# A change to a kernel

A Trainium2 kernel in raw Bass. Each change is traced through the code before it is run; then its result is given, and at the end why.

## The inputs

From the reference program:

~~~python
D_MODEL = 1024
BATCH = 1
SEQ = 256
DEPTH = 1
A_HEADS = 8
A_HEAD_DIM = 64
A_WIDTH = A_HEADS * A_HEAD_DIM
MOBA_BLOCK = 256
MOBA_TOPK = 3
MOBA_Q_CHUNK = 32
B_HEADS = 8
B_NOPE = 64
B_ROPE = 32
B_V = 64
B_WIDTH = B_HEADS * B_V
Q_LORA = 256
KV_LORA = 128
MLA_Q_BLOCK = 128
PEER_HEADS = 8
PEER_NKEYS = 128
PEER_EXPERTS = PEER_NKEYS * PEER_NKEYS
PEER_HALF = 128
PEER_QDIM = 2 * PEER_HALF
PEER_TOPK = 16
PEER_TOKEN_CHUNK = 128
ROPE_THETA = 10000.0
RMS_EPS = 1e-6
IN_WIDTHS = (A_WIDTH, A_WIDTH, A_WIDTH, Q_LORA, KV_LORA, B_ROPE, D_MODEL, D_MODEL)
IN_TOTAL = 3 * A_WIDTH + Q_LORA + KV_LORA + B_ROPE + 2 * D_MODEL
DEPTH_2 = 2
PLE_DIM = 256
N_EVEN = (DEPTH_2 + 1) // 2
N_ODD = DEPTH_2 // 2
A_WIDTH_2 = D_MODEL // 2
A_GROUPS = 4
A_GROUP_DIM = A_WIDTH_2 // A_GROUPS
A_CHUNK = 128
B_HEADS_2 = 4
B_HEAD_DIM = (D_MODEL // 2) // B_HEADS_2
B_WIDTH_2 = B_HEADS_2 * B_HEAD_DIM
B_CONV = 4
B_CHUNK = 64
C_HEADS = 8
C_HEAD_DIM = D_MODEL // (2 * C_HEADS)
Q_BLOCK = 128
def setup_inputs(seed=0):
    out = dict(first_inputs(seed))
    for name, value in second_inputs(seed + 1).items():
        if name != "x":
            out[name + "_2"] = value
    return out
def setup_inputs(seed=0):
    import zlib
    import numpy as np
    out = dict(_drawn_inputs(seed))
    spreads = {}
    factors = {'mix_norm_g': 7.725,
     'q_norm_g': 8.0,
     'kv_norm_g': 8.0,
     'ffn_norm_g': 26.08,
     'gmlp_v_gain_2': 3.643,
     'gdn_a_log_2': 3.092,
     'attn_q_gain_2': 2.991,
     'attn_k_gain_2': 3.301,
     'diff_lambda_2': 5.582,
     'ln_ple_2': 5.002}
    for name, (base, spread) in spreads.items():
        noise = np.random.default_rng([zlib.crc32(name.encode()), seed]).standard_normal(out[name].shape)
        drawn = base * np.exp(spread * noise) if base else spread * noise
        out[name] = __import__('jax').numpy.asarray(drawn.astype(out[name].dtype))
    for name, factor in factors.items():
        out[name] = (out[name] * factor).astype(out[name].dtype)
    return out
~~~

## The kernel

This version passes the check below. Parts that the changes do not touch are left out, as marked.

~~~python
from contextlib import ExitStack
import math
import numpy as np
import concourse.bass as bass
from concourse import mybir
F32 = mybir.dt.float32
F32R = mybir.dt.float32r
BF16 = mybir.dt.bfloat16
FP16 = mybir.dt.float16
U32 = mybir.dt.uint32
I32 = mybir.dt.int32
ACT = mybir.ActivationFunctionType
ALU = mybir.AluOpType
AX_X = mybir.AxisListType.X
P = 128
# ... lines 16 to 26 left out
PE_H, NKEYS, TOPK = 8, 128, 16
# ... lines 28 to 31 left out
GATE = 2.0 ** 15
TURN = [6.28125, 0.00193500518798828125, 2 * math.pi - 6.28125 - 0.00193500518798828125]
D_FF = 4 * D
PLE = 256
LAM_INIT = 0.8 - 0.6 * math.exp(-0.3)
RING = 4
AHEAD = 3
# ... lines 39 to 62 left out
def chunk_plan():
    plan, first = [], {}
    def rows(name, src, blocks, c0, width):
        first[name] = len(plan)
        plan.extend((src, "row", k, c0, width) for k in blocks)
    def cols(name, src, blocks):
        first[name] = len(plan)
# ... lines 70 to 88 left out
    for layer in range(2):
        if layer:
# ... lines 91 to 95 left out
            first["out_o"] = len(plan)
            plan.extend(("w_out_o", "pair", b, 512 * n, D) for n, b in OUT_ORDER)
        first[f"mlp{layer}"] = len(plan)
        for f in range(D_FF // P + 1):
            if f < D_FF // P:
                plan.append((f"w_mlp1_{layer}", "col", f, 0, D))
# ... lines 102 to 105 left out
    return plan, first
PLAN, FIRST = chunk_plan()
GROUPS = ["qk", "vc", "ga", "qup", "kvup", "br_a", "br_b", "wout", "v", "zba", "uv", "out_e",
          "mlp0", "gate0", "ple0", "q1", "k1", "mlp1", "gate1", "ple1"]
U0, V0 = FIRST["u"], FIRST["v"]
HALF = NKEYS // 2
QUAD = 4
BETWEEN = 2180
# ... lines 114 to 119 stand in the diff
LOOPS.update({FIRST[f"mlp{n}"] + MLP_SKIP: MLP_ROUNDS for n in range(2)})
SOLVE = [
    ("a", "kbT", "kT", -1), ("aT", "kT", "kbT", -1),
    ("N2", "N1T", "N1", 1), ("N2T", "N1", "N1T", 1),
    ("Y+", "YT", "N2", 2), ("YT+", "N2", "YT", 2),
# ... lines 125 to 141 left out
    for name, count in signals:
# ... lines 143 to 173 left out
def program(nc, ins, out):
    ctx = ExitStack()
    with ctx:
        base = -(-nc.sbuf_base // 32) * 32
        def at(name, offset, shape, dtype=F32):
            return nc.alloc_sbuf_tensor_at(name, shape, dtype, offset=base + offset)
        sems = {}
        def sem(name):
            name = SHARED.get(name, (name, 0))[0]
            if name not in sems:
                sems[name] = ctx.enter_context(nc.semaphore(name))
            return sems[name]
        def upto(name, value):
            return value + SHARED.get(name, (name, 0))[1]
        KB = 1024
        BIG, HT, MISC = 48 * KB, 176 * KB, 192 * KB
        w_raw = at("w_raw", 0, [P, RING, 1024])
        w_hi = at("w_hi", 16 * KB, [P, RING, 1024], F32R)
        w_lo = at("w_lo", 32 * KB, [P, RING, 1024], F32R)
# ... lines 193 to 247 left out
        def big(name, kb, shape, dtype=F32):
            assert kb * KB + 4 * int(np.prod(shape[1:])) <= 128 * KB, name
            return at(name, BIG + int(kb * KB), shape, dtype)
# ... lines 251 to 275 left out
        sums = big("sums", 119.625, [P, 16, 2])
# ... lines 277 to 279 left out
        act_e = big("act_e", 0, [P, NKEYS, SEQ])
        QPT = big("QPT", 64, [P, 16, SEQ])
        KST = big("KST", 80, [P, 16, NKEYS])
        SC = big("SC", 88, [P, NT, 16, NKEYS])
# ... lines 284 to 290 left out
        tk_pf = big("tk_pf", 115, [P, 2, NT, PE_H, TOPK])
        tk_c = big("tk_c", 117, [P, 256])
        tk_sel = big("tk_sel", 118, [P, 2, NT, PE_H, TOPK])
        tk_e = big("tk_e", 96, [P, PE_H, TOPK, TOPK])
        W_hi = at("W_hi", HT, [P, 4, SEQ], F32R)
# ... lines 296 to 301 stand in the diff
        RB = big("RB", 119, [P, SEQ])
        QKVF = big("QKVF", 9, [P, 12, SEQ])
        UV = big("UV", 21, [P, NT, D])
        Z = big("Z", 29, [P, NT, 512])
        Qt = big("Qt", 33, [P, NT, G_H, P])
# ... lines 307 to 362 left out
        acc = [ctx.enter_context(nc.psum_tensor(f"acc{i}", [P, 512], F32)) for i in range(4)]
        col = [ctx.enter_context(nc.psum_tensor(f"col{i}", [P, 512], F32)) for i in range(2)]
        mb = [ctx.enter_context(nc.psum_tensor(f"mb{i}", [P, 512], F32)) for i in range(2)]
# ... lines 366 to 428 left out
        def used(eng, j, i=0):
            eng.wait_ge(sem(f"used{j % RING}"), upto(f"used{j % RING}", j // RING + i + 1))
        @block.sync
        def _(sp):
            sp.dma_start(X[:, 0, :], x_dram[:, 0, :]).then_inc(sem("x0_in"), 16)
            sp.dma_start(cols[:, :], ins["cols"]).then_inc(sem("cols_in"), 16)
            def load(j, src=None, i=0):
                s = j % RING
                use = j // RING + i
                if j >= RING:
                    sp.wait_ge(sem(f"hi{s}"), upto(f"hi{s}", use))
                    sp.wait_ge(sem(f"lo{s}"), upto(f"lo{s}", use))
                width = PLAN[j][4]
                dst = w_raw[:, s, 0:width]
                if PLAN[j][1] == "pair":
                    dst = dst.rearrange("p (k c) -> p k c", k=2)
                sp.dma_start(dst, src_of(j) if src is None else src).then_inc(sem(f"raw{s}"), 16)
            j = 0
            while j < len(PLAN):
                if j == RING:
                    sp.dma_start(pos_i[:, :], ins["positions"]).then_inc(sem("pos_in"), 16)
                    sp.dma_start(rows_f[:, :], ins["freqs"].to_broadcast([P, N_FREQ])).then_inc(
                        sem("freq_in"), 16)
                if j == FIRST["query"] + 5:
                    sp.wait_ge(sem("ev_wout"), upto("ev_wout", 4))
                    sp.dma_start(KST[:, :, :], ins["sub_keys"]).then_inc(sem("keys_in"), 16)
                if j == FIRST["query"] + 8:
                    sp.wait_ge(sem("ev_wout"), upto("ev_wout", 4))
# ... lines 457 to 476 stand in the diff
                j += 1
            for b in range(4):
                t, c = b // 2, slice((b % 2) * 512, (b % 2 + 1) * 512)
                sp.wait_ge(sem("x_ple1"), upto("x_ple1", b + 1))
                sp.dma_start(out_dram[:, t, c], X[:, t, c]).then_inc(sem("stored"), 16)
            sp.wait_ge(sem("stored"), 64)
            sp.wait_ge(sem("x_spilled"), 16)
        @block.tensor
        def _(pe):
            mm = nc.tensor.matmul
            def hi_in(j, i=0):
                pe.wait_ge(sem(f"hi{j % RING}"), upto(f"hi{j % RING}", j // RING + i + 1))
            def lo_in(j, i=0):
                pe.wait_ge(sem(f"lo{j % RING}"), upto(f"lo{j % RING}", j // RING + i + 1))
            def chunk_in(j, i=0):
                hi_in(j, i)
                lo_in(j, i)
            def row_chunk(j, i, hi, lo, first, last, freed=None, second_half=None, order=range(NT),
# ... lines 495 to 514 left out
                m.then_inc(sem(f"used{s}"), 1)
            def row_group(g, freed, hi=None, lo=None, blocks=None, norm=None, before=None,
                          stream=None, last_by_half=False, **chunk):
                j0 = FIRST[g]
                hi = hi or (lambda k: lambda t: hT_hi[:, k, t * P:(t + 1) * P])
                lo = lo or (lambda k: lambda t: hT_lo[:, k, t * P:(t + 1) * P])
                count = last_of[g] - j0 + 1
# ... lines 522 to 531 left out
            def col_chunk(j, i, bank, norm=None, hi=hT_hi, lo=hT_lo):
# ... lines 533 to 543 left out
                m.then_inc(sem(f"used{s}"), 1)
# ... lines 545 to 598 left out
            def scores(u):
# ... lines 600 to 605 left out
                mm(col[u % 2][:, P:3 * P], q[:, P:2 * P], k, start=True, stop=True).then_inc(
                    sem("scores"), 1)
            def causal_fills(u, probs, done, freed):
# ... lines 609 to 613 left out
                m.then_inc(sem(done), 1)
            def values(u, pt, v, o, done):
                mm(o(0), pt[:, 0:P], v(0), start=True, stop=True)
                mm(o(1), pt[:, P:2 * P], v(0), start=True, stop=False)
                mm(o(1), pt[:, 2 * P:3 * P], v(1), start=False, stop=True).then_inc(sem(done), 1)
# ... lines 619 to 641 left out
            def y_map(br, b, bank, done):
# ... lines 643 to 648 left out
                m.then_inc(sem(done), 1)
            def gate_b(u):
# ... lines 651 to 667 left out
                if kk:
                    m.then_inc(sem(f"used{s}"), 1)
# ... lines 670 to 727 left out
            for n in range(16):
# ... lines 729 to 737 left out
                col_chunk(FIRST["query"] + n, 0, n % 2, norm=T_QUERY if n == 0 else None,
                          hi=hq_hi, lo=hq_lo)
                if n in (5, 8, 12):
                    key_scores((5, 8, 12).index(n))
            def u_chunk(q, r):
                n = r * 4 + q
                if not (isinstance(n, int) and n < 2):
                    pe.wait_ge(sem("u_sum"), n - 1)
                slot = (U0 + q) % RING
                chunk_in(U0 + q, r)
                wh = w_hi[:, slot, :].rearrange("p (k n) -> p k n", k=KD)
                wl = w_lo[:, slot, :].rearrange("p (k n) -> p k n", k=KD)
                both = col[q % 2][:, :].rearrange("p (a s) -> p a s", a=2)
# ... lines 751 to 755 left out
                m.then_inc(sem(f"used{slot}"), 1)
            def gates(s):
                pe.wait_ge(sem("hot"), s + 1)
                if s >= 2:
                    pe.wait_ge(sem("gated"), s - 1)
                for t in range(QUAD):
                    o = mb[s % 2][:, t * P:(t + 1) * P]
# ... lines 763 to 770 stand in the diff
                    pe.wait_ge(sem("W_lo"), n + 1)
                    row_chunk(V0 + q, r, lambda t: hi[:, q, t * P:(t + 1) * P],
                              lambda t: lo[:, q, t * P:(t + 1) * P],
                              first and q == 0, last and q == 3,
                              second_half=(lambda: pe.wait_ge(sem("u_gated"), STEPS))
                              if first and q == 0 else None)
# ... lines 777 to 783 left out
            with pe.Fori(1, LOOPED // 4) as r:
# ... lines 785 to 794 left out
                u_chunk(n % 4, n // 4)
            pe.wait_ge(sem("pk_E"), upto("pk_E", 2))
            for s in range(0, STEPS, 2):
                gates(s)
                gates(s + 1)
# ... lines 800 to 808 stand in the diff
            pe.wait_ge(sem("r_diag"), 1)
            for t in range(NT):
                m = mm(mb[0][:, t * P:(t + 1) * P], ones[:, :], RD[:, t, :], start=True, stop=True)
            m.then_inc(sem("r_row"), 1)
            for n in range(12):
# ... lines 814 to 816 left out
            def token_major():
# ... lines 818 to 822 left out
                for t in range(NT):
                    mm(col[t][:, 0:G_H], masks[:, 2, :], stat[:, 16 + 4 * t:20 + 4 * t], start=True,
# ... lines 825 to 848 left out
            def uv_half(k, t):
# ... lines 850 to 853 left out
                for n, (a, b) in enumerate(splits_of(j)):
                    o, end = acc[2 * t + n][:, 0:b - a], k == KD - 1
# ... lines 856 to 860 left out
                if t:
                    m.then_inc(sem(f"used{s}"), 1)
# ... lines 863 to 883 left out
            def out_half(k, t):
# ... lines 885 to 888 left out
                for n, (a, b) in enumerate(splits_of(j)):
                    o, end = acc[2 * t + n][:, 0:b - a], k == KD - 1
# ... lines 891 to 895 left out
                if t:
                    m.then_inc(sem(f"used{s}"), 1)
# ... lines 898 to 1021 left out
            def gated_projection(layer):
# ... lines 1023 to 1029 left out
                for b in range(4):
                    t, c = b // 2, slice((b % 2) * 512, (b % 2 + 1) * 512)
                    pe.wait_ge(sem(f"ev_gate{layer}"), upto(f"ev_gate{layer}", b + 1))
                    for k in range(PLE // P):
                        s, r, end = (j0 + k) % RING, slice(t * P, (t + 1) * P), k == PLE // P - 1
# ... lines 1035 to 1169 left out
        def _(act):
            f = nc.scalar.activation
            counts = {}
            def then(ins, name):
                counts[name] = counts.get(name, 0) + 1
                ins.then_inc(sem(name), 1)
                act.wait_ge(sem(name), upto(name, counts[name]))
            def split(j, i=0):
                s = j % RING
                act.wait_ge(sem(f"raw{s}"), upto(f"raw{s}", (j // RING + 1 + i) * 16))
                if j >= RING:
                    used(act, j - RING, i)
                w = PLAN[j][4] if j < len(PLAN) else D
                f(w_hi[:, s, 0:w], w_raw[:, s, 0:w], ACT.Copy).then_inc(sem(f"hi{s}"), 1)
            done = [0]
# ... lines 1185 to 1195 left out
            def turned(turn, dst=hT_hi, behind=()):
                for k in range(KD):
                    if k % 2 == 0:
                        act.wait_ge(sem("xnT"), 4 * (turn - (turn > T_EXPERTS)) + k // 2 + 1)
                    f(dst[:, k, :], banks_of(turn)[k // 2][:, (k % 2) * SEQ:(k % 2 + 1) * SEQ],
                      ACT.Copy, scale=gain_of(turn, k)).then_inc(sem("hT_hi"), 1)
# ... lines 1202 to 1211 left out
            halves = lambda m: lambda t, n: m[:, t, n * 512:(n + 1) * 512]
            def stream_hi(name, fills=range(4)):
                for b in fills:
                    act.wait_ge(sem(name + "_T"), upto(name + "_T", b + 1))
                    f(hT_hi[:, 2 * b:2 * b + 2, :].rearrange("p k s -> p (k s)"), mb[b % 2][:, :],
                      ACT.Copy).then_inc(sem(name + "_H"), 1)
# ... lines 1218 to 1245 left out
            for b in range(4):
                act.wait_ge(sem("qa_T"), upto("qa_T", b + 1))
                f(QTA[:, 2 * b:2 * b + 2, :].rearrange("p a s -> p (a s)"), mb[b % 2][:, :],
                  ACT.Copy, scale=-A_DH ** -0.5 if b < 2 else 1.0).then_inc(sem("qa_E"), 1)
# ... lines 1250 to 1254 left out
            def copy_probs(u, dst, full, free, n, signal):
# ... lines 1256 to 1258 left out
                f(dst[:, n % 2, :], mb[n % 2][:, 0:3 * P], ACT.Copy).then_inc(sem(signal), 1)
# ... lines 1260 to 1267 left out
            for u in range(A_H + B_H):
# ... lines 1269 to 1271 left out
                f(Pr[:, u % 2, 0:P], Sm[:, u % 2, 0:P], ACT.Exp, bias=mx[:, u, 0:1], scale=-1.0,
                  accum_out=sums[:, u, 0:1]).then_inc(sem("exp0"), 1)
                f(Pr[:, u % 2, P:3 * P], Sm[:, u % 2, P:3 * P], ACT.Exp, bias=mx[:, u, 1:2],
                  scale=-1.0, accum_out=sums[:, u, 1:2]).then_inc(sem("exp"), 1)
                if u == 1:
                    for n in range(2):
# ... lines 1278 to 1280 left out
                        f(VB[:, 1, 4 * n:4 * n + 4, :], kv[:, :, B_NOPE:], ACT.Copy).then_inc(
# ... lines 1282 to 1290 left out
                if 12 <= u <= 13:
                    b = u - 12
                    act.wait_ge(sem("yA_T"), b + 1)
                    f(yA_hi[:, 2 * b:2 * b + 2, :].rearrange("p k s -> p (k s)"), mb[(u + 1) % 2][:, :],
                      ACT.Copy).then_inc(sem("yA_H"), 1)
# ... lines 1296 to 1308 left out
            def key_scores(b):
                for t in range(NT):
                    act.wait_ge(sem("scT"), 2 * b + t + 1)
                    f(SC[:, t, 4 * b:4 * b + 4, :].rearrange("p a n -> p (a n)"), mb[t][:, :],
                      ACT.Copy, scale=rstd[:, t:t + 1]).then_inc(sem("sc"), 1)
            for n in range(16):
                if n == 3:
                    for k in range(KD):
                        if k % 2 == 0:
                            act.wait_ge(sem("fullT"), k + 2)
                        f(hT_hi[:, k, :], block_of(T_EXPERTS, k), ACT.Copy).then_inc(
# ... lines 1320 to 1324 left out
                f(QPT[:, n, :], col[n % 2][:, 0:SEQ], ACT.Copy).then_inc(sem("qp"), 1)
            def u_chunk(q, r):
                split(U0 + q + AHEAD, r)
                act.wait_ge(sem("u_sum"), r * 4 + q + 1)
                f(act_e[:, r * 4 + q, :], sum_ps[q % 2], ACT.Gelu).then_inc(sem("gelu"), 1)
            def keep_gates(s):
# ... lines 1331 to 1334 left out
                f(act_e[:, known:NKEYS, tok], gate[:, known:NKEYS, :], ACT.Copy).then_inc(
                    sem("gate_kept"), 1)
            def gelu_gated(s):
                n, known = HALF + s, QUAD * (s + 1)
                act.wait_ge(sem("u_sum"), n + 1)
# ... lines 1340 to 1359 left out
            for s in range(STEPS - 1):
# ... lines 1361 to 1363 left out
                split(U0 + HALF + s + AHEAD)
            keep_gates(STEPS - 1)
            gelu_gated(STEPS - 2)
            def first_hi(q):
                f(W0_hi[:, q, :], act_e[:, q, :], ACT.Copy).then_inc(sem("W_hi"), 1)
            act.wait_ge(sem("gated"), STEPS)
            first_hi(0)
            first_hi(1)
            split(U0 + HALF + STEPS - 1 + AHEAD)
            gelu_gated(STEPS - 1)
            def gated_hi(r, q):
                c = 4 * r + q % 4 if q < 4 else 4 * (r + 1) + q % 4
                q, n = q % 4, r if q < 4 else r + 1
                if not (isinstance(c, int) and c < 4):
                    used(act, V0 + q, n - 1)
                f(W_hi[:, q, :], act_e[:, c, :], ACT.Copy).then_inc(sem("W_hi"), 1)
            def v_round(r, count=4):
                for q in range(4):
# ... lines 1382 to 1392 stand in the diff
            row_squares("ev_v", (1,))
            split_to(FIRST["zba"] + 7)
            row_squares("x_final", range(NT))
            split_to(FIRST["qkv_e"] + 1)
            act.wait_ge(sem("r12"), 1)
            for t in range(NT):
                x = f(RD[:, t, :], ident[:, :], ACT.Copy, scale=r12[:, t:t + 1])
# ... lines 1400 to 1403 left out
            for t in range(NT):
                acc_full(act, "zba", 2 * t + 1)
                f(stat[:, 8 * t:8 * t + 8], acc[2 * t + 1][:, 0:8], ACT.Copy,
                  scale=r12[:, t:t + 1]).then_inc(sem("ba"), 1)
            act.wait_ge(sem("sp"), upto("sp", 1))
# ... lines 1409 to 1421 left out
            act.wait_ge(sem("sp"), upto("sp", 2))
# ... lines 1423 to 1451 left out
            def odd_maps(ns):
                for n in ns:
                    act.wait_ge(sem("fT_T"), upto("fT_T", n + 1))
                    f(fT[:, n % 4, n // 4, :, :].rearrange("p h d -> p (h d)"), mb[1][:, :],
                      ACT.Copy).then_inc(sem("fT_A"), 1)
# ... lines 1457 to 1485 left out
            for s, (result, _, _, _) in enumerate(SOLVE):
# ... lines 1487 to 1492 left out
                for t in range(NT):
                    if result in PLAIN:
                        n = NT * s + t
                        act.wait_ge(sem("sv"), n + 1)
                        f(plain[result][:, t, :, :].rearrange("p h f -> p (h f)"),
                          solve_banks[n % 6][:, :], ACT.Copy).then_inc(sem("sv_A"), 1)
# ... lines 1499 to 1505 left out
            def delta_hi(t):
                act.wait_ge(sem("oc_T"), upto("oc_T", 3 + t))
                f(hT_hi[:, 4:8, t * P:(t + 1) * P], mb[t][:, :].rearrange("p (k s) -> p k s", k=4),
                  ACT.Copy).then_inc(sem("oc_H"), 1)
# ... lines 1510 to 1577 left out
            for b in range(4):
                act.wait_ge(sem("qm_T"), upto("qm_T", b + 1))
                f(QKT[:, 2 * b:2 * b + 2, :].rearrange("p a s -> p (a s)"), mb[b % 2][:, :],
                  ACT.Copy).then_inc(sem("qm_E"), 1)
# ... lines 1582 to 1591 left out
            def o1_hi(b, bank):
                act.wait_ge(sem("o1_T"), b + 1)
                f(hT_hi[:, 2 * b:2 * b + 2, :].rearrange("p k s -> p (k s)"), bank[:, :],
                  ACT.Copy).then_inc(sem("o1_H"), 1)
# ... lines 1596 to 1624 left out
        def _(pool):
            g = nc.gpsimd
            counts = {}
            def then(ins, name):
                counts[name] = counts.get(name, 0) + 1
                ins.then_inc(sem(name), 1)
                pool.wait_ge(sem(name), upto(name, counts[name]))
# ... lines 1632 to 1644 left out
            def rest(j, i=0):
                s = j % RING
                pool.wait_ge(sem(f"hi{s}"), upto(f"hi{s}", j // RING + 1 + i))
                if j >= RING:
                    used(pool, j - RING, i)
# ... lines 1650 to 1655 stand in the diff
                causal_mask(causal1, NEG)
                for c, base in ((0, 0), (1, P), (2, 0)):
                    g.iota(dist[:, c * P:(c + 1) * P], [[-1, P]], base=base, channel_multiplier=1,
                           allow_small_or_imprecise_dtypes=True).then_inc(sem("iota"), 1)
                then(g.memset(ones[:, :], 1.0), "ones")
# ... lines 1661 to 1674 left out
                    within(m, size)
                triangle(0, -1, -1, 1)
                triangle(1, -1, 1, -1)
                triangle(2, 0, 1, -1)
                then(g.tensor_tensor(masks[:, 4, :], masks[:, 5, :], masks[:, 3, :], ALU.subtract),
                     "masks")
                then(g.tensor_tensor(masks[:, 5, :], ones[:, :], masks[:, 5, :], ALU.subtract),
                     "masks")
                pool.wait_ge(sem("wst_in"), 16)
                g.affine_select(out=WST[:, :, :], in_=WST[:, :, :], compare_op=ALU.is_ge, fill=0.0,
                                base=0, pattern=[[0, M_G], [1, P]], channel_multiplier=-1).then_inc(
                    sem("wst"), 1)
            then(g.memset(minus_half[:, :], -0.5), "half")
            norms = [0]
            def row_rstd():
                for t in range(NT):
                    r = slice(t, t + 1)
                    pool.wait_ge(sem("ss"), 4 * norms[0] + 2 * t + 2)
                    then(g.tensor_tensor(ms[:, r], ss[:, t, 0:1], ss[:, t, 1:2], ALU.add), "ms")
                    then(g.tensor_scalar(ms[:, r], ms[:, r], EPS, None, ALU.add), "ms")
# ... lines 1695 to 1697 left out
            def rope_cs(heads_=None):
                cs = [ang[:, :, ph, 32:48] for ph in (1, 0)]
                return cs if heads_ is None else [c.unsqueeze(2).to_broadcast([P, NT, heads_, 16])
                                                  for c in cs]
            def rotate_key():
# ... lines 1703 to 1712 left out
                g.tensor_tensor(rk[4], rk[0], rk[1], ALU.subtract).then_inc(sem("rope_k"), 1)
                g.tensor_tensor(rk[5], rk[2], rk[3], ALU.add).then_inc(sem("rope_k"), 1)
                pool.wait_ge(sem("rope_k"), 6)
                for n in range(2):
                    g.tensor_copy(KF[:, :, :, 64 + 16 * n:80 + 16 * n],
                                  rk[4 + n].unsqueeze(2).to_broadcast([P, NT, 8, 16])).then_inc(
                        sem("rope_b"), 1)
            def rotate_queries():
# ... lines 1721 to 1730 left out
                g.tensor_tensor(x1, rq[0], rq[1], ALU.subtract).then_inc(sem("rope_p"), 1)
                pool.wait_ge(sem("rope_p"), 5)
                g.tensor_tensor(x2, rq[2], rq[3], ALU.add).then_inc(sem("rope_q"), 1)
# ... lines 1734 to 1753 left out
            def delta_and_gmlp_maps():
# ... lines 1755 to 1765 left out
                for t in range(NT):
                    for m in range(M_G):
                        i = 4 * t + m
                        x = UV[:, t, 512 + m * P:512 + (m + 1) * P]
                        last = g.tensor_scalar(x, x, gsum[:, i:i + 1], gvar[:, i:i + 1], ALU.add,
# ... lines 1771 to 1781 left out
            while j < len(PLAN):
# ... lines 1783 to 1792 left out
                for layer in range(2):
                    if j == FIRST[f"gate{layer}"]:
                        row_rstd()
                        have_rstd(pool, R_MLP[layer])
                        g.tensor_tensor(rsq, rstd[:, :], rstd[:, :], ALU.mult).then_inc(
# ... lines 1798 to 1803 stand in the diff
                    with pool.Fori(0, LOOPS[j]) as i:
                        for q in range(4):
                            rest(j + q, i)
                    j += 4 * LOOPS[j]
                    continue
# ... lines 1809 to 1838 left out
        def _(dve):
            v = nc.vector
            counts = {}
            def then(ins, name="dve"):
                counts[name] = counts.get(name, 0) + 1
                ins.then_inc(sem(name), 1)
                dve.wait_ge(sem(name), upto(name, counts[name]))
# ... lines 1846 to 1857 left out
            def turned(turn, hi=hT_hi, lo=hT_lo, behind=()):
                for k in range(KD):
                    if k % 2 == 0:
                        dve.wait_ge(sem("hT_hi"), KD * turn + k + 2)
                    v.scalar_tensor_tensor(
# ... lines 1863 to 1865 left out
                        op0=ALU.mult, op1=ALU.subtract).then_inc(sem("hT"), 1)
                    if k in behind:
                        early_lo(behind.index(k))
            def stream_T(name, fills=range(4)):
                for b in fills:
                    dve.wait_ge(sem(name + "_H"), upto(name + "_H", b + 1))
                    k = slice(2 * b, 2 * b + 2)
                    v.tensor_tensor(hT_lo[:, k, :].rearrange("p k s -> p (k s)"), mb[b % 2][:, :],
                                    hT_hi[:, k, :].bitcast(F32).rearrange("p k s -> p (k s)"),
                                    ALU.subtract).then_inc(sem(name + "_E"), 1)
# ... lines 1876 to 1909 left out
            def early_lo(j):
                s, w = j % RING, PLAN[j][4]
                dve.wait_ge(sem(f"hi{s}"), upto(f"hi{s}", j // RING + 1))
                if j >= RING:
                    used(dve, j - RING)
                v.tensor_tensor(w_lo[:, s, 0:w], w_raw[:, s, 0:w], w_hi[:, s, 0:w].bitcast(F32),
                                ALU.subtract).then_inc(sem(f"lo{s}"), 1)
# ... lines 1917 to 2026 left out
            halves = [(t, n) for n in range(2) for t in range(NT)]
            gated = {}
# ... lines 2029 to 2067 left out
            for k in range(KD):
                if k % 2 == 0:
                    dve.wait_ge(sem("hT_hi"), KD * T_EXPERTS + k + 2)
                v.tensor_tensor(hT_lo[:, k, :], block_of(T_EXPERTS, k),
                                hT_hi[:, k, :].bitcast(F32), ALU.subtract).then_inc(sem("hT"), 1)
            summed = [0]
            def both_halves():
# ... lines 2075 to 2078 left out
                v.tensor_reduce(sum_ps[n % 2], col[n % 2][:, :].rearrange("p (a s) -> p s a", a=2),
                                AX_X, ALU.add).then_inc(sem("u_sum"), 1)
# ... lines 2081 to 2114 left out
            first = first_ps.rearrange("p (t h a) -> p t h a", t=NT, h=PE_H)
# ... lines 2116 to 2142 left out
            done = {}
            for m in range(2):
                for t in range(NT):
# ... lines 2146 to 2149 left out
                    def in_turn(ops):
                        for p, hs in enumerate(parts):
                            room(352)
                            if p in done:
                                dve.wait_ge(sem("dve"), done[p])
# ... lines 2155 to 2207 left out
            def apply_gates(s):
# ... lines 2209 to 2212 left out
                dve.wait_ge(sem("gate_kept"), s + 1)
                dve.wait_ge(sem("gelu"), known)
                e = act_e[:, 0:known, tok]
                v.tensor_tensor(e, gate[:, 0:known, :], e, ALU.mult).then_inc(sem("gated"), 1)
            def merge(s):
                dve.wait_ge(sem("gelu"), HALF + s + 1)
                dve.wait_ge(sem("gate_kept"), s + 1)
                dve.wait_ge(sem("gated"), s + 1)
# ... lines 2221 to 2223 left out
            def gated_lo(c, q, hi=W_hi, lo=W_lo):
                dve.wait_ge(sem("W_hi"), c + 1)
                v.tensor_tensor(lo[:, q, :], act_e[:, c, :], hi[:, q, :].bitcast(F32),
                                ALU.subtract).then_inc(sem("W_lo"), 1)
# ... lines 2228 to 2235 left out
            for s in range(STEPS):
                if s:
                    both_halves()
                if s + 2 < STEPS:
# ... lines 2240 to 2243 left out
                if s + 2 < STEPS:
                    second_hot(s + 2)
            gated_lo(0, 0, W0_hi, W0_lo)
            gated_lo(1, 1, W0_hi, W0_lo)
            both_halves()
            merge(STEPS - 1)
            def weight_lo(j, i):
                s = j % RING
                dve.wait_ge(sem(f"hi{s}"), upto(f"hi{s}", j // RING + 1 + i))
# ... lines 2253 to 2267 stand in the diff
            dve.wait_ge(sem("rows_in"), 16)
            for t in range(NT):
                have_rstd(dve, R_LAST, t)
                for h in range(2):
                    c = slice(h * 512, (h + 1) * 512)
# ... lines 2273 to 2282 left out
            then(v.tensor_tensor(th(sp_x), th(sp_a), over(rows[:, R_DT:R_DT + 4], [P, NT, 4], 1),
                                 ALU.add))
            then(v.tensor_scalar(sp_e, sp_x, -1.0, None, ALU.mult))
            then(v.tensor_tensor(sp_e, sp_e, sp_x, ALU.min), "sp")
            def softplus():
                dve.wait_ge(sem("sp_exp"), upto("sp_exp", 1))
                then(v.tensor_scalar(sp_u, sp_e, 1.0, None, ALU.add), "sp")
# ... lines 2290 to 2426 left out
            def delta_lo(t):
                dve.wait_ge(sem("oc_H"), upto("oc_H", 3 + t))
                s = slice(t * P, (t + 1) * P)
                v.tensor_tensor(hT_lo[:, 4:8, s], mb[t][:, :].rearrange("p (k s) -> p k s", k=4),
                                hT_hi[:, 4:8, s].bitcast(F32), ALU.subtract).then_inc(
# ... lines 2432 to 2688 left out
~~~

## The check

Each version is built for the chip and then run in the instruction-level simulator with its race detector on. The run must end, and the outputs must be finite and agree with the reference within bounds. A version can fail by a data race, a semaphore race, a deadlock, NaN or inf, wrong values, a read of memory that it has not written, or a refusal by the build. The simulator fills memory that was never written with NaN and refuses most reads of bytes that still belong to an earlier tile.

## Change 1, to the kernel above

~~~diff
--- before.py
+++ after.py
@@ -114,6 +114,8 @@
 FILLED_AT = HALF - 4
 STEPS = SEQ // QUAD
 LOOPED = HALF - 4
+PAIRED, UNPAIRED = 6, NKEYS // 4 - 1
+PAIRS_V = UNPAIRED - PAIRED
 MLP_SKIP = 3
 MLP_ROUNDS = (D_FF // P - 2) // 2
 LOOPS = {U0: NKEYS // 4, V0: NKEYS // 4}
@@ -296,6 +298,14 @@
         W_lo = at("W_lo", HT + 12 * KB, [P, 4, SEQ], F32R)
         XB = at("XB", HT + 4 * KB, [P, NT, D])
         rows = big("rows", 0, [P, R_ALL])
+        VT_hi = big("VT_hi", 0, [P, 4, 512], F32R)
+        VT_lo = big("VT_lo", 8, [P, 4, 512], F32R)
+        VS = big("VS", 16, [P, 4, P])
+        VS_hi = big("VS_hi", 18, [P, 4, P], F32R)
+        VS_lo = big("VS_lo", 20, [P, 4, P], F32R)
+        VE = big("VE", 16, [P, 512])
+        SUMS_OVER = 22
+        VT = at("VT", HT + 4 * KB, [P, 4, 512])
         hq_hi = big("hq_hi", 0, [P, KD, SEQ], F32R)
         hq_lo = big("hq_lo", 8, [P, KD, SEQ], F32R)
         RD = big("RD", 93, [P, NT, P])
@@ -457,20 +467,28 @@
                     sp.dma_start(x_spill, X[:, :, :]).then_inc(sem("x_spilled"), 16)
                 if j == FIRST["zba"]:
                     used(sp, V0 + 1)
+                    sp.wait_ge(sem("T_lo"), 2 * PAIRS_V)
                     sp.wait_ge(sem("x_spilled"), 16)
                     sp.dma_start(XB[:, :, :], x_spill).then_inc(sem("x_back"), 16)
                     sp.wait_ge(sem("gate"), STEPS)
                     sp.dma_start(WST[:, :, :], ins["gmlp_w"]).then_inc(sem("wst_in"), 16)
                     sp.wait_ge(sem("W_lo"), ROWS_OVER)
+                    sp.wait_ge(sem("paired"), PAIRS_V)
                     sp.dma_start(rows[:, :], ins["rows"].to_broadcast([P, R_ALL])).then_inc(
                         sem("rows_in"), 16)
                 if j in LOOPS:
-                    with sp.Fori(0, LOOPS[j]) as i:
+                    def four_chunks(i):
                         for q in range(4):
                             name, kind, b = PLAN[j + q][:3]
                             n = i * (PLAN[j + 4 + q][2] - b) + b
                             src = ins[name][n] if kind == "col" else ins[name][bass.ds(n * P, P), :]
                             load(j + q, src, i)
+                    with sp.Fori(0, PAIRED + 1 if j == V0 else LOOPS[j]) as i:
+                        four_chunks(i)
+                    if j == V0:
+                        with sp.Fori(PAIRED + 1, LOOPS[j]) as i:
+                            sp.wait_ge(sem("t_sum"), i * 3 - 3 * PAIRED)
+                            four_chunks(i)
                     j += 4 * LOOPS[j]
                     continue
                 load(j)
@@ -763,8 +781,38 @@
                     mm(o, hot2[:, s % 2, t, :], hot1_hi[:, s % 2, t, :], start=True, stop=False)
                     m = mm(o, hot2[:, s % 2, t, :], hot1_lo[:, s % 2, t, :], start=False, stop=True)
                 m.then_inc(sem("gate"), 1)
-            def v_round(r, first=False, last=False):
-                for q in range(4):
+            def v_pair(r, first=False, last=False):
+                s0, s1 = V0 % RING, (V0 + 1) % RING
+                a, b = slice(0, 512), slice(512, 1024)
+                def product(o, hi, lo, b_hi, b_lo, begin=False, end=False):
+                    mm(o[:, :], hi, b_hi, start=begin, stop=False)
+                    mm(o[:, :], hi, b_lo, start=False, stop=False)
+                    return mm(o[:, :], lo, b_hi, start=False, stop=end)
+                if first:
+                    pe.wait_ge(sem("u_sum"), NKEYS)
+                    pe.wait_ge(sem("gated"), STEPS)
+                    pe.wait_ge(sem("gate_kept"), STEPS)
+                pe.wait_ge(sem("W_hi"), r * 4 + 2)
+                pe.wait_ge(sem("W_lo"), r * 4 + 2)
+                chunk_in(V0, r)
+                product(col[0], W_hi[:, 0, 0:P], W_lo[:, 0, 0:P], w_hi[:, s0, a], w_lo[:, s0, a],
+                        first, last).then_inc(sem(f"used{s0}"), 1)
+                chunk_in(V0 + 1, r)
+                product(acc[0], W_hi[:, 1, 0:P], W_lo[:, 1, 0:P], w_hi[:, s1, a], w_lo[:, s1, a])
+                pe.wait_ge(sem("S_hi"), r - (PAIRED - 1))
+                pe.wait_ge(sem("S_lo"), r - (PAIRED - 1))
+                product(acc[1], VS_hi[:, 3, :], VS_lo[:, 3, :], w_hi[:, s1, b],
+                        w_lo[:, s1, b]).then_inc(sem(f"used{s1}"), 1)
+                for i, (o, n, t) in enumerate(((col[1], 1, 1), (mb[1], 0, 0), (mb[0], 2, 2))):
+                    if i % 2 == 0:
+                        pe.wait_ge(sem("T_hi"), r * 2 - (2 * PAIRED - 1 - i // 2))
+                        pe.wait_ge(sem("T_lo"), r * 2 - (2 * PAIRED - 1 - i // 2))
+                    product(o, VS_hi[:, n, :], VS_lo[:, n, :], VT_hi[:, t, :], VT_lo[:, t, :],
+                            first, last)
+                product(acc[2], W_hi[:, 1, P:2 * P], W_lo[:, 1, P:2 * P], VT_hi[:, 3, :],
+                        VT_lo[:, 3, :]).then_inc(sem("paired"), 1)
+            def v_round(r, first=False, last=False, chunks=range(4)):
+                for q in chunks:
                     n = r * 4 + q
                     hi, lo = (W0_hi, W0_lo) if first and q < 2 else (W_hi, W_lo)
                     pe.wait_ge(sem("W_hi"), n + 1)
@@ -800,9 +848,16 @@
                 u_chunk(s % 4, (HALF + s) // 4)
                 u_chunk((s + 1) % 4, (HALF + s + 1) // 4)
             v_round(0, first=True)
-            with pe.Fori(1, NKEYS // 4 - 1) as r:
+            with pe.Fori(1, PAIRED) as r:
                 v_round(r)
-            v_round(NKEYS // 4 - 1, last=True)
+            v_pair(PAIRED, first=True)
+            v_round(PAIRED, chunks=(2, 3))
+            with pe.Fori(PAIRED + 1, UNPAIRED - 1) as r:
+                v_pair(r)
+                v_round(r, chunks=(2, 3))
+            v_pair(UNPAIRED - 1, last=True)
+            v_round(UNPAIRED - 1, chunks=(2, 3))
+            v_round(UNPAIRED, last=True)
             raw_T(T_EVEN, "ev_v")
             row_group("zba", "ev_v", norm=T_EVEN)
             pe.wait_ge(sem("ones"), 1)
@@ -1382,11 +1437,41 @@
                     split(V0 + q + AHEAD, r)
                     if q < count:
                         gated_hi(r, q + 2)
+            def next_pair(r, first=False):
+                j, s = V0 + 4, V0 % RING
+                act.wait_ge(sem(f"raw{s}"), upto(f"raw{s}", (j // RING + 1 + r) * 16))
+                used(act, j - RING, r)
+                f(w_hi[:, s, 0:512], w_raw[:, s, 0:512], ACT.Copy).then_inc(sem(f"hi{s}"), 1)
+                split(j + 1, r)
+                if first:
+                    used(act, V0 + 1, r)
+                    act.wait_ge(sem("W_lo"), SUMS_OVER)
+                else:
+                    act.wait_ge(sem("paired"), r - (PAIRED - 1))
+                f(W_hi[:, 0:2, :], act_e[:, bass.ds(r * 4 + 4, 2), :], ACT.Copy).then_inc(
+                    sem("W_hi"), 2)
+                act.wait_ge(sem("s_sum"), r * 3 - 3 * (PAIRED - 2))
+                f(VS_hi[:, :, :], VS[:, :, :], ACT.Copy).then_inc(sem("S_hi"), 1)
+                for i in range(2):
+                    act.wait_ge(sem("t_sum"), r * 3 - (3 * PAIRED - 4 - 2 * i))
+                    f(VT_hi[:, 2 * i:2 * i + 2, :], VT[:, 2 * i:2 * i + 2, :], ACT.Copy).then_inc(
+                        sem("T_hi"), 1)
+            def paired_round(r, first=False):
+                split(V0 + AHEAD, r)
+                gated_hi(r, 2)
+                gated_hi(r, 3)
+                next_pair(r, first)
+                split(V0 + 6, r)
             act.wait_ge(sem("u_gated"), STEPS)
             v_round(0)
-            with act.Fori(1, NKEYS // 4 - 1) as r:
+            with act.Fori(1, PAIRED - 1) as r:
                 v_round(r)
-            v_round(NKEYS // 4 - 1, count=2)
+            paired_round(PAIRED - 1, first=True)
+            with act.Fori(PAIRED, UNPAIRED - 1) as r:
+                paired_round(r)
+            act.wait_ge(sem("paired"), PAIRS_V)
+            v_round(UNPAIRED - 1)
+            v_round(UNPAIRED, count=2)
             done[0] = FIRST["zba"] + AHEAD
             row_squares("ev_v", (0,))
             turned(T_EVEN)
@@ -1650,6 +1735,42 @@
                 w = PLAN[j][4]
                 g.tensor_tensor(w_lo[:, s, 0:w], w_raw[:, s, 0:w], w_hi[:, s, 0:w].bitcast(F32),
                                 ALU.subtract).then_inc(sem(f"lo{s}"), 1)
+            def gate_sums(r):
+                done = r * 3 - 3 * PAIRED
+                a = act_e[:, r * 4, :].rearrange("p (a s) -> p a s", a=2)
+                g.tensor_tensor(VS[:, 0:2, :], a, act_e[:, bass.ds(r * 4, 2), P:2 * P],
+                                ALU.subtract).then_inc(sem("s_sum"), 1)
+                pool.wait_ge(sem("s_sum"), done + 1)
+                g.tensor_tensor(VS[:, 2, :], VS[:, 1, :], act_e[:, r * 4, 0:P],
+                                ALU.subtract).then_inc(sem("s_sum"), 1)
+                pool.wait_ge(sem("s_sum"), done + 2)
+                g.tensor_tensor(VS[:, 3, :], VS[:, 2, :], act_e[:, r * 4 + 1, 0:P],
+                                ALU.add).then_inc(sem("s_sum"), 1)
+            def weight_sums(r, first):
+                s0, s1 = V0 % RING, (V0 + 1) % RING
+                for q, s in enumerate((s0, s1)):
+                    pool.wait_ge(sem(f"raw{s}"),
+                                 upto(f"raw{s}", ((V0 + 4 + q) // RING + 1 + r) * 16))
+                if not first:
+                    pool.wait_ge(sem("T_lo"), r * 2 - 2 * (PAIRED - 1))
+                done = r * 3 - 3 * (PAIRED - 1)
+                halves = w_raw[:, :, :].rearrange("p r (n c) -> p (r n) c", n=2)
+                b11, b22 = 2 * s0, 2 * s1 + 1
+                g.tensor_tensor(VT[:, 0:2, :], halves[:, b22:b11 + 1:b11 - b22, :],
+                                halves[:, b11 + 1, :].unsqueeze(1).to_broadcast([P, 2, 512]),
+                                ALU.add).then_inc(sem("t_sum"), 1)
+                pool.wait_ge(sem("t_sum"), done + 1)
+                g.tensor_tensor(VT[:, 2, :], VT[:, 1, :], w_raw[:, s1, 512:1024], ALU.add).then_inc(
+                    sem("t_sum"), 1)
+                pool.wait_ge(sem("t_sum"), done + 2)
+                g.tensor_tensor(VT[:, 3, :], VT[:, 2, :], w_raw[:, s1, 0:512], ALU.add).then_inc(
+                    sem("t_sum"), 1)
+            def paired_round(r, first=False, last=False):
+                weight_sums(r, first)
+                rest(V0 + AHEAD, r)
+                if not last:
+                    pool.wait_ge(sem("S_lo"), r - (PAIRED - 2))
+                    gate_sums(r + 2)
             def block_masks():
                 pool.wait_ge(sem("gate"), STEPS)
                 used(pool, V0 + 1)
@@ -1798,6 +1919,12 @@
                             sem("rsq"), 1)
                 if j == V0 + AHEAD:
                     block_masks()
+                    pool.wait_ge(sem("W_lo"), SUMS_OVER)
+                    gate_sums(PAIRED)
+                    paired_round(PAIRED - 1, first=True)
+                    with pool.Fori(PAIRED, UNPAIRED - 2) as r:
+                        paired_round(r)
+                    paired_round(UNPAIRED - 2, last=True)
                     j = FIRST["zba"] + AHEAD
                     continue
                 if j in LOOPS and j != V0:
@@ -2253,15 +2380,59 @@
                 used(dve, j - RING, i)
                 v.tensor_tensor(w_lo[:, s, :], w_raw[:, s, :], w_hi[:, s, :].bitcast(F32),
                                 ALU.subtract).then_inc(sem(f"lo{s}"), 1)
-            with dve.Fori(0, NKEYS // 4 - 1) as r:
+            def v_round(r):
                 for q in range(4):
                     gated_lo(r * 4 + q + 2, (q + 2) % 4)
                     weight_lo(V0 + q + AHEAD, r)
+            def paired_round(r):
+                gated_lo(r * 4 + 2, 2)
+                gated_lo(r * 4 + 3, 3)
+                j, s = V0 + 4, V0 % RING
+                dve.wait_ge(sem(f"hi{s}"), upto(f"hi{s}", j // RING + 1 + r))
+                used(dve, j - RING, r)
+                v.tensor_tensor(w_lo[:, s, 0:512], w_raw[:, s, 0:512], w_hi[:, s, 0:512].bitcast(F32),
+                                ALU.subtract).then_inc(sem(f"lo{s}"), 1)
+                weight_lo(j + 1, r)
+                dve.wait_ge(sem("W_hi"), r * 4 + 6)
+                v.tensor_tensor(W_lo[:, 0:2, :], act_e[:, bass.ds(r * 4 + 4, 2), :],
+                                W_hi[:, 0:2, :].bitcast(F32), ALU.subtract).then_inc(sem("W_lo"), 2)
+                dve.wait_ge(sem("S_hi"), r - (PAIRED - 2))
+                v.tensor_tensor(VS_lo[:, :, :], VS[:, :, :], VS_hi[:, :, :].bitcast(F32),
+                                ALU.subtract).then_inc(sem("S_lo"), 1)
+                for i in range(2):
+                    dve.wait_ge(sem("T_hi"), r * 2 - (2 * PAIRED - 3 - i))
+                    n = slice(2 * i, 2 * i + 2)
+                    v.tensor_tensor(VT_lo[:, n, :], VT[:, n, :], VT_hi[:, n, :].bitcast(F32),
+                                    ALU.subtract).then_inc(sem("T_lo"), 1)
+                weight_lo(V0 + 6, r)
+            def pair_sums():
+                dve.wait_ge(sem("paired"), PAIRS_V)
+                dve.wait_ge(sem("x_back"), 16)
+                def add(src, t, n, sign):
+                    c = slice(n * 512, (n + 1) * 512)
+                    then(v.scalar_tensor_tensor(out=XB[:, t, c], in0=src[:, :], scalar=sign / GATE,
+                                                in1=XB[:, t, c], op0=ALU.mult, op1=ALU.add))
+                then(v.tensor_copy(VE[:, :], col[0][:, :]))
+                add(col[0], 0, 0, 1.0)
+                then(v.tensor_tensor(VE[:, :], mb[0][:, :], VE[:, :], ALU.add))
+                add(VE, 0, 1, -1.0)
+                add(col[1], 0, 1, 1.0)
+                add(col[1], 1, 1, 1.0)
+                then(v.tensor_tensor(VE[:, :], mb[1][:, :], VE[:, :], ALU.add))
+                add(VE, 1, 0, 1.0)
+                add(VE, 1, 1, -1.0)
+            with dve.Fori(0, PAIRED - 1) as r:
+                v_round(r)
+            paired_round(PAIRED - 1)
+            with dve.Fori(PAIRED, UNPAIRED - 1) as r:
+                paired_round(r)
+            v_round(UNPAIRED - 1)
             for q in range(4):
                 if q < 2:
                     gated_lo(NKEYS - 2 + q, q + 2)
+                if q == 1:
+                    pair_sums()
                 weight_lo(V0 + q + AHEAD, NKEYS // 4 - 1)
-            dve.wait_ge(sem("x_back"), 16)
             residual("v", XB, 1.0 / GATE)
             dve.wait_ge(sem("ev_v"), upto("ev_v", 4))
             turned(T_EVEN)
~~~

### Trace

1. Hunks in order.
- Constants: PAIRED=6, UNPAIRED=31, PAIRS_V=25.
- SBUF: VT_hi, VT_lo, VS, VS_hi, VS_lo and VE lie over the start of act_e. VT is at HT+4 KB.
- SP: new waits on T_lo and paired before XB and rows. The V0 loop is split, and its second part waits on t_sum.
- PE: v_pair(r) makes seven products into col[0], col[1], mb[0], mb[1], acc[0..2]. Rounds 6..30 use it for chunks 0 and 1.
- ACT: next_pair and paired_round, feeding W_hi, S_hi, T_hi.
- Pool: gate_sums (s_sum), weight_sums (t_sum), and `rest(V0 + AHEAD, r)`, all called after `block_masks()`.
- DVE: paired_round (W_lo, S_lo, T_lo), and pair_sums folding four banks into XB.

2. Is the seven-product algebra right? Let A11, A21 be the halves of gate chunk 4r, A12, A22 those of 4r+1, and Bqn the weight halves. VS holds A11-A21, A21-A22, A21-A22-A11, and that plus A12. With `b11, b22 = 2 * s0, 2 * s1 + 1`, the slice gives two rows when s0=3 and s1=0: indices 1 and 6. V0 % 4 rests on left-out plan lines. VT then holds B22+B12, B11+B12, B11+B12+B22, and that plus B21. For output (0,1): -(P1+P6)+P5+P3 = A11·B12 + A12·B22. For (1,0): P1+P6+P7+P4 = A21·B11 + A22·B21. For (1,1): P5-(P1+P6+P7) = A21·B12 + A22·B22. The signs in pair_sums match all of them.

3. Do the overlays hit live act_e? One chunk is 1 KiB per partition. VT_hi covers chunks 0..7, VT_lo 8..15, VS and its copies 16..21. SUMS_OVER=22 means gated_lo(21) has finished, the second reader after ACT. Both Pool and ACT wait `W_lo >= 22`. DVE reaches that count at round 4, `gated_lo(4*4+5, 1)`, before anything paired, so those bytes are dead.

4. Are W_hi[0:2] and W_lo[0:2] overwritten while PE reads A22? At ACT r=5 the first flag waits used(V0+1, 5). At r=6 it waits paired >= 1, incremented by the last product of pair 6. Before round 30, ACT waits paired >= 25. DVE waits W_hi >= 4r+6, which is 26 at r=5: 24 singles plus 2. That buffer is covered.

5. Counts for S and T. PE at r=6 wants S_hi 1, T_hi 1 then 2. ACT at r=5 wants s_sum 3, t_sum 1 then 3. DVE at r=5 wants S_hi 1, T_hi 1 and 2. Pool at r=6 wants T_lo 2 before rewriting VT. At r=29, ACT asks s_sum 75 and t_sum 73 then 75, and T_lo ends at 50 = 2*PAIRS_V. All agree with 25 pairs.

6. PSUM. v_pair(first) waits u_sum 128, gated 64 and gate_kept 64 before taking col and mb. v_round(0) has already waited u_gated 64. start=True is set once per new bank, and the acc banks keep accumulating. The Trainium skill's PSUM page says a first_mm clears only its own bank and quadrants, so starting col[0] does not touch acc[0]. pair_sums reads col and mb after paired 25, while PE writes only acc. Each VectorE instruction there takes at most one PSUM tensor, which is legal. No conflict appears.

7. lo of V0+3: Pool's rest covers r=5..29, while DVE covers 0..4, 30 and 31. The handover goes through hi, which ACT increments after used, which PE increments after the earlier lo. The two incrementers are ordered.

8. Raw slots: can a load overwrite what Pool still sums? SP at i=7 waits `t_sum >= 7*3 - 18 = 3`, Pool's three sums of round 6 weights. At i=31 it waits 75. So the overwrite is closed, but SP now depends on Pool during the V0 loop. Where is Pool by then?

9. Pool at `j == V0 + AHEAD` runs `block_masks()` first, then waits W_lo 22, then does `gate_sums(PAIRED)` and `paired_round(PAIRED - 1, first=True)`, whose weight_sums gives t_sum 1..3. The printed body of block_masks waits gate 64 and used(V0+1), builds dist, ones and masks, then at the same indentation has `pool.wait_ge(sem("wst_in"), 16)` followed by the affine_select on WST. The next statement one level out is the minus_half memset. Lines 1661 to 1674 are left out; nothing printed ends the function there.

10. Who increments wst_in? Only SP's `sp.dma_start(WST[:, :, :], ins["gmlp_w"]).then_inc(sem("wst_in"), 16)`, under `if j == FIRST["zba"]`. SP walks j upward, and zba comes after the whole V0 loop. Before reaching it, SP must run i=7..31, each with the t_sum wait.

11. Trips by hand. SP loads rounds 0..6 in its first loop: load i=6 needs hi and lo of round 5, made for V0 and V0+1 by the round 4 v_round, so that goes through. At i=7 SP waits t_sum >= 3. t_sum is 0, because Pool is in block_masks waiting wst_in >= 16. wst_in is 0, because the DMA is issued after SP's loop. The cycle is SP -> t_sum -> Pool -> wst_in -> SP. Could another path raise t_sum? Its only increments are in weight_sums, on Pool, called only after block_masks.

12. A second link in the same cycle: SP at zba also waits `T_lo >= 50` ahead of the WST load, and T_lo requires t_sum through ACT's T_hi. So even without the loop wait, WST would not arrive. In the old code every hi and lo that SP's loop needed from chunk V0+3 of round 0 onward came from ACT and DVE, so Pool could sit on wst_in throughout the V rounds. ACT would stop in next_pair(5) at s_sum 3, DVE at S_hi 1, and PE in round 5 or at pair 6.

13. Remaining: VT under XB is guarded by T_lo 50, and rows over VT_hi by paired 25. VE shares VS bytes whose last readers precede paired 25. Seven semaphores are added; whether they fit cannot be read from the left-out allocation lines.

14. Weighing: the arithmetic, overlays and counts hold. The SP–Pool cycle depends on no timing and is met at the first paired round. The one reservation is the omitted stretch inside block_masks, which could hide a function boundary. A hang is forecast.

Verdict before the run: it deadlocks (chance of passing: 17 in 100).

### Result

The version deadlocked.

~~~text
DeadlockException: Deadlock detected!
simulate(): machine quiescent with 39 timeline(s) still parked — deadlock:
  core 0 I-10258: parked on SemWait { wait: SyncWait { sync_type: semaphore, id: 124, ant_name: Some("wst_in"), wait_mode: sem_ge_imm, wait_value: Some(16), wait_reg: None }, receive_overhead_ns: 35 }
  core 0 I-13281: parked on SemWait { wait: SyncWait { sync_type: semaphore, id: 163, ant_name: Some("S_hi"), wait_mode: sem_ge_imm, wait_value: Some(1), wait_reg: None }, receive_overhead_ns: 7 }
  core 0 I-14369: parked on SemWait { wait: SyncWait { sync_type: semaphore, id: 113, ant_name: Some("lo2"), wait_mode: sem_ge_reg, wait_value: None, wait_reg: Some("SP_tmp_477") }, receive_overhead_ns: 0 }
  core 0 I-4823: parked on SemWait { wait: SyncWait { sync_type: semaphore, id: 113, ant_name: Some("lo2"), wait_mode: sem_ge_reg, wait_value: None, wait_reg: Some("PE_tmp_4783") }, receive_overhead_ns: 29 }
[cut]
~~~

## Trying a fix

Steps 9 to 12 found it: `wst_in` at 16 parks Pool in `block_masks()`. Step 11 misplaces SP's stop: it parks on `lo2`, which round 5's `rest(V0 + AHEAD, r)` raises, before the `t_sum` wait. The WST mask must follow Pool's last paired round.

~~~diff
--- before.py
+++ after.py
@@ -1802,8 +1802,4 @@
                 then(g.tensor_tensor(masks[:, 5, :], ones[:, :], masks[:, 5, :], ALU.subtract),
                      "masks")
-                pool.wait_ge(sem("wst_in"), 16)
-                g.affine_select(out=WST[:, :, :], in_=WST[:, :, :], compare_op=ALU.is_ge, fill=0.0,
-                                base=0, pattern=[[0, M_G], [1, P]], channel_multiplier=-1).then_inc(
-                    sem("wst"), 1)
             then(g.memset(minus_half[:, :], -0.5), "half")
             norms = [0]
@@ -1926,4 +1922,8 @@
                         paired_round(r)
                     paired_round(UNPAIRED - 2, last=True)
+                    pool.wait_ge(sem("wst_in"), 16)
+                    g.affine_select(out=WST[:, :, :], in_=WST[:, :, :], compare_op=ALU.is_ge, fill=0.0,
+                                    base=0, pattern=[[0, M_G], [1, P]], channel_multiplier=-1).then_inc(
+                        sem("wst"), 1)
                     j = FIRST["zba"] + AHEAD
                     continue
~~~

Pool now reaches `gate_sums` and `rest` without the WST load, so `lo2`, `s_sum` and `t_sum` can rise. SP's last `t_sum` wait is 75, which Pool's round 29 supplies, and `T_lo` then reaches 50. No count or address changes. The paired rounds have never run to their end, so a race at the overlays, or `rows` reaching past 16 KB into `VE`, could still show; the sizes are left out. Chance of passing: 77 in 100.

The patched version passed the check.

The pass confirms that moving the mask behind Pool's last paired round removes the cycle, and that the paired arithmetic, counts and overlays meet the check; the patched version was not run on a chip. The patch cures the fault and adds no excess order: the WST load already waited behind `T_lo` 50. All seven products stay, and no overlap is given up. The feared `rows` race did not show.

## Why change 1 failed

The rule comes from the code: a wait cannot be met if its only increment lies behind the waiting engine's own later work. Before the change the `wst_in` wait was harmless, because from chunk V0+3 of round 0 onward ACT and DVE alone made every `hi` and `lo` of the V rounds. The semaphore cycle is in the program, so a chip would hang as well (not run).

The trace in hindsight. The forecast was right. Steps 9 and 10 decided it, by placing `wst_in` ahead of Pool's sums and its DMA behind SP's loop.

Step 11 is false in "so that goes through": trip i=6 also loads V0+3, whose round-5 `lo` comes from Pool, as step 7 itself had counted (r=5..29). "At i=7 SP waits t_sum >= 3" is therefore false too, since SP never gets to that trip. The cycle that the step names has the wrong first link for the same reason: it runs SP -> `lo2` -> Pool -> `wst_in` -> SP.

Step 12's stops for ACT and DVE hold, and `S_hi` 1 is printed. Steps 9 and 14 rested on left-out lines in `block_masks`; the result and the patched version settle that the wait stood there. Step 13's semaphore doubt is settled by the build.

To carry over. When a change gives an engine new work that others need, list every wait ahead of that work on its queue, and check that each one's increment does not lie behind a consumer of the new work, here the loader's own slot reuse.
